# A change to a kernel

A Trainium2 kernel in Tile. Each change is traced through the code before it is run; then its result is given, and at the end why.

## The inputs

From the reference program:

~~~python
D_MODEL = 1024
BATCH = 1
SEQ = 256
DEPTH = 2
N_A = (DEPTH + 1) // 2
N_B = DEPTH // 2
HEAD_DIM = 64
A_GROUPS = 3
A_HEADS_PER_GROUP = 5
A_HEADS = A_GROUPS * A_HEADS_PER_GROUP
A_WIDTH = A_HEADS * HEAD_DIM
DILATED_PATTERNS = ((128, 1), (512, 4), (2048, 16))
QUERY_BLOCK = 128
ROT_DIM = HEAD_DIM // 4
ROPE_THETA = 500000.0
NEG_INF = -1e30
CHUNK = 128
GMLP_HALF = 2 * D_MODEL
GMLP_GROUPS = 8
N_EXPERT_GROUPS = 4
EXPERTS_PER_GROUP = 4
N_EXPERTS = N_EXPERT_GROUPS * EXPERTS_PER_GROUP
TOP_K_INNER = 2
D_EXPERT = 256
EPS = 1e-6
kernel_name = "hybrid_dilated_attn_gmlp_hmoe_encoder"
_drawn_inputs = setup_inputs
def setup_inputs(seed: int = 0) -> dict:
    key = jax.random.key(seed)
    ks = jax.random.split(key, 24)
    f32 = jnp.float32
    def nrm(k, shape, fan_in, s=1.0):
        return jax.random.normal(k, shape, f32) * (s * fan_in ** -0.5)
    def gain(k, shape):
        return 1.0 + 0.02 * jax.random.normal(k, shape, f32)
    D = D_MODEL
    return {
        "x": jax.random.normal(ks[0], (BATCH, SEQ, D), f32),
        "c": jax.random.normal(ks[1], (BATCH, D), f32),
        "norm_mix": gain(ks[2], (DEPTH, D)),
        "norm_ffn": gain(ks[3], (DEPTH, D)),
        "w_ada": nrm(ks[4], (DEPTH, D, 6 * D), D, 0.5),
        "b_ada": 0.01 * jax.random.normal(ks[5], (DEPTH, 6 * D), f32),
        "a_w_qkv": nrm(ks[6], (N_A, D, 3 * A_WIDTH), D),
        "a_w_o": nrm(ks[7], (N_A, A_WIDTH, D), A_WIDTH),
        "b_w_in": nrm(ks[8], (N_B, D, 2 * GMLP_HALF), D),
        "b_v_gain": gain(ks[9], (N_B, GMLP_HALF)),
        "b_w_s": nrm(ks[10], (N_B, GMLP_GROUPS, CHUNK, CHUNK), CHUNK),
        "b_b_s": 1.0 + 0.01 * jax.random.normal(ks[11], (N_B, GMLP_GROUPS, CHUNK), f32),
        "b_w_o": nrm(ks[12], (N_B, GMLP_HALF, D), GMLP_HALF),
        "r_w_group": nrm(ks[13], (DEPTH, D, N_EXPERT_GROUPS), D),
        "r_b_group": 0.01 * jax.random.normal(ks[14], (DEPTH, N_EXPERT_GROUPS), f32),
        "r_w_expert": nrm(ks[15], (DEPTH, N_EXPERT_GROUPS, D, EXPERTS_PER_GROUP), D),
        "r_b_expert": 0.01 * jax.random.normal(ks[16], (DEPTH, N_EXPERT_GROUPS, EXPERTS_PER_GROUP), f32),
        "e_w_gate": nrm(ks[17], (DEPTH, N_EXPERTS, D, D_EXPERT), D),
        "e_w_up": nrm(ks[18], (DEPTH, N_EXPERTS, D, D_EXPERT), D),
        "e_w_down": nrm(ks[19], (DEPTH, N_EXPERTS, D_EXPERT, D), D_EXPERT),
        "final_norm": gain(ks[20], (D,)),
    }
def setup_inputs(seed=0):
    import zlib
    import numpy as np
    out = dict(_drawn_inputs(seed))
    spreads = {}
    factors = {'norm_mix': 4.728,
     'norm_ffn': 3.771,
     'b_ada': 2.864,
     'b_v_gain': 8.0,
     'b_b_s': 8.0,
     'r_b_group': 5.013,
     'r_b_expert': 8.0,
     'final_norm': 2.951}
    for name, (base, spread) in spreads.items():
        noise = np.random.default_rng([zlib.crc32(name.encode()), seed]).standard_normal(out[name].shape)
        drawn = base * np.exp(spread * noise) if base else spread * noise
        out[name] = __import__('jax').numpy.asarray(drawn.astype(out[name].dtype))
    for name, factor in factors.items():
        out[name] = (out[name] * factor).astype(out[name].dtype)
    return out
~~~

## The kernel

This version passes the check below. Parts that the changes do not touch are left out, as marked.

~~~python
from contextlib import ExitStack
import concourse.bass as bass
import concourse.tile as tile
from concourse import mybir
from concourse._compat import with_exitstack
F32 = mybir.dt.float32
F32R = mybir.dt.float32r
BF16 = mybir.dt.bfloat16
I32 = mybir.dt.int32
U32 = mybir.dt.uint32
AF = mybir.ActivationFunctionType
OP = mybir.AluOpType
AX = mybir.AxisListType
PSUM = bass.MemoryType.PSUM
P = 128
D = 1024
T = 256
DC = D // P
NB = T // P
NH = 15
HD = 64
NE = 16
CAP = 64
# ... lines 24 to 29 stand in the diff
def encoder(ctx: ExitStack, tc: tile.TileContext, a: dict, out: bass.AP, dbg=None):
# ... lines 31 to 42 stand in the diff
        return t
    def bank(name, shape=(P, 512)):
        return ps.tile(list(shape), F32, name=name, tag="b", bufs=4)
    def bank2(name, shape=(P, 1024)):
        return ps.tile(list(shape), F32, name=name, tag="s", bufs=2)
    mm = nc.tensor.matmul
    V, S, G = nc.vector, nc.scalar, nc.gpsimd
    def rows(src, n):
        return bass.AP(tensor=src.tensor, offset=src.offset, ap=[[0, P], [1, n]])
    X = [const.tile([P, D], F32, name=f"X{b}") for b in range(NB)]
    cact = const.tile([P, D], F32, name="cact")
    for b in range(NB):
        nc.sync.dma_start(X[b], a["x"][b * P:(b + 1) * P, :])
    nc.scalar.dma_start(cact, rows(a["c"], D))
    cst = const.tile([P, C_N], F32, name="cst")
    nc.scalar.dma_start(cst, a["cst"])
    cols = const.tile([P, K_N], F32, name="cols")
    nc.scalar.dma_start(cols, a["cols"])
    wr = const.tile([P, 2, DC, 32], F32, name="wr")
# ... lines 62 to 64 left out
    ident = cst[:, C_ID:C_ID + P]
    iota = cst[:, C_IOTA:C_IOTA + CAP]
    iota4 = cst[:, C_I4:C_I4 + 4]
    junk = const.tile([P, D], BF16, name="junk")
    nhalf = const.tile([P, 1], F32, name="nhalf")
# ... lines 70 to 74 left out
    zeros = const.tile([P, 512], BF16, name="zeros")
# ... lines 76 to 95 left out
    def gains(l, f, j0, j1):
# ... lines 97 to 102 left out
        for j in [slice(j0, j1)]:
# ... lines 104 to 106 left out
            V.tensor_tensor(b[:, j], modc[l][:, o(sh)], cols[:, o(kb + sh)], op=OP.add)
    def row_gate(l, f):
        c0 = 40 if f else 16
        col = sm.tile([P, DC], F32, name="gcol")
        V.tensor_tensor(col, modc[l][:, c0:c0 + 8], cols[:, K_B + 48 * l + c0:K_B + 48 * l + c0 + 8], op=OP.add)
        g = const.tile([P, D], F32, name=f"gt{l}{f}", tag="gt", bufs=2)
        for h in range(2):
            p = bank("pgt", (P, 4, P))
            for j in range(4):
                nc.tensor.transpose(p[:, j, :], col[:, 4 * h + j:4 * h + j + 1].to_broadcast([P, P]), ident)
            S.activation(g[:, h * 512:(h + 1) * 512], p.rearrange("p a b -> p (a b)"), AF.Copy)
        gt[l, f] = g
    def ada(n):
        for _ in range(n):
            if ada_next[0] >= 48:
                return
            l, i = divmod(ada_next[0], 24)
            ada_next[0] += 1
            w = load("wada", a["w_ada"][l, i])
            for h, c in enumerate(ada_cols(l, i)):
                V.scalar_tensor_tensor(junk, w[:, h * D:(h + 1) * D], 1.0, cact, op0=OP.mult, op1=OP.mult,
# ... lines 128 to 147 stand in the diff
            p = bank("ptr", (P, 4, P))
# ... lines 149 to 250 stand in the diff
            for g in range(3):
                i = 3 * h + g
# ... lines 253 to 269 stand in the diff
                PT[h] = big("PT", (P, 6, T))
            e = prob.pop(s)
            for u in range(2):
                p = bank("pP", (P, 3, P))
# ... lines 274 to 284 stand in the diff
                c = i // 2
                if i % 2 == 0:
                    pav[c] = bank("pav", (P, T))
                r = slice((i % 2) * HD, (i % 2) * HD + HD)
                for kb in range(NB):
                    mm(pav[c][r, :], VV[:, kb, i * HD:(i + 1) * HD], PT[h][:, 2 * POS[g] + kb, :],
# ... lines 291 to 433 stand in the diff
        xlo = big("xlo", (P, NB, D), F32R)
        hT = big("hT", (P, DC, T))
        for b in range(NB):
            r = rstd_of(X[b], b)
            V.tensor_scalar_mul(xnf[:, b, :], X[b], r)
            def evac(b, h, p):
                for j in range(4):
                    k = 4 * h + j
                    o = hT[:, k, b * P:(b + 1) * P]
                    if j % 2:
                        S.activation(o, p[:, j, :], AF.Identity, bias=bb[:, k:k + 1], scale=g[:, k:k + 1])
                    else:
                        V.tensor_scalar(o, p[:, j, :], g[:, k:k + 1], bb[:, k:k + 1], op0=OP.mult, op1=OP.add)
            transpose_rows(xnf[:, b, :], b, evac)
        for b in range(NB):
            S.activation(xhi[:, b, :], xnf[:, b, :], AF.Copy)
            G.tensor_tensor(xlo[:, b, :], xnf[:, b, :], xhi[:, b, :].bitcast(F32), op=OP.subtract)
        pl = bank("pl", (P, T))
        for k in range(DC):
# ... lines 453 to 459 stand in the diff
            nc.tensor.transpose(pt[:, b, :], lt[:, b * P:(b + 1) * P], ident)
        L = sm.tile([P, NB, 32], F32, name="L", bufs=1)
        V.tensor_reduce(L, pt.rearrange("p b (t c) -> p b c t", t=4), axis=AX.X, op=OP.add)
        rbl = rb[:, None, 20 * l:20 * l + 20].to_broadcast([P, NB, 20])
        V.tensor_tensor(LG[:, :, 0:4], L[:, :, 0:4], rbl[:, :, 0:4], op=OP.add)
        V.tensor_tensor(L[:, :, 4:20], L[:, :, 4:20], rbl[:, :, 4:20], op=OP.add)
        m8 = sm.tile([P, 2, NB, 8], F32, name="m8", bufs=1)
        i8 = sm.tile([P, 2, NB, 8], U32, name="i8", bufs=1)
        for b in range(NB):
            V.max(m8[:, 0, b, :], LG[:, b, :])
        for b in range(NB):
            V.max_index(i8[:, 0, b, :], m8[:, 0, b, :], LG[:, b, :])
        fi = sm.tile([P, 3, NB], F32, name="fi", bufs=1)
        V.tensor_copy(fi[:, 0, :], i8[:, 0, :, 0])
        ohg = sm.tile([P, NB, 4], F32, name="ohg", bufs=1)
        i4 = iota4[:, None, :].to_broadcast([P, NB, 4])
        V.tensor_tensor(ohg, i4, fi[:, 0, :, None].to_broadcast([P, NB, 4]), op=OP.is_equal)
        tmp = sm.tile([P, NB, 4, 4], F32, name="tmp", bufs=1)
        for b in range(NB):
            V.tensor_tensor(tmp[:, b], L[:, b, 4:20].rearrange("p (g e) -> p e g", e=4),
                            ohg[:, b, None, :].to_broadcast([P, 4, 4]), op=OP.mult)
# ... lines 481 to 501 left out
        V.tensor_tensor(rk, pr, af, op=OP.mult)
# ... lines 503 to 540 left out
        V.scalar_tensor_tensor(nx, mc[:, 0, :], 3 * CAP + 0.5, mc[:, 1, :], op0=OP.is_gt, op1=OP.add)
        self_ = sel.rearrange("p b e c -> p b (e c)")
        sgf = sg.rearrange("p b e c -> p b (e c)")
        xeT, wts, pgu = {}, {}, {}
        def gather(q, part=None):
            if not part:
                xeT[q] = big("xeT", (P, DC, T))
            for h in range(4) if part is None else (2 * part, 2 * part + 1):
                p = bank("pg", (P, 2, T))
                for u in range(2):
                    d = 2 * h + u
                    for b in range(NB):
                        for xi, x_ in enumerate((xhi, xlo)):
                            mm(p[:, u, :], x_[:, b, d * P:(d + 1) * P], self_[:, b, q * T:(q + 1) * T],
                               start=(b == 0 and xi == 0), stop=(b == 1 and xi == 1), skip_group_check=True)
                for u in range(2):
                    d = 2 * h + u
                    if u:
                        S.activation(xeT[q][:, d, :], p[:, u, :], AF.Identity, bias=bb[:, d:d + 1],
                                     scale=g[:, d:d + 1])
                    else:
                        V.tensor_scalar(xeT[q][:, d, :], p[:, u, :], g[:, d:d + 1], bb[:, d:d + 1],
# ... lines 563 to 569 stand in the diff
            for e in range(2):
                wts[p][e] = load("wdn", a["e_dn"][l, 2 * p + e], (P, 2, D))
        def gate_up(p, o, x, c0, k0, k1):
            for k in range(k0, k1):
                for e in range(2):
                    mm(o[e * CAP:(e + 1) * CAP, :], x[:, k, c0 + e * CAP:c0 + (e + 1) * CAP],
                       wts[p][e, k // 4][:, (k % 4) * 512:(k % 4 + 1) * 512], start=(k == 0), stop=(k == 7),
                       skip_group_check=True)
        def slots(src):
            t = bank("pst", (P, T))
            for b in range(NB):
# ... lines 581 to 591 stand in the diff
        def turn(s):
# ... lines 593 to 603 stand in the diff
                    for e in range(2):
                        mm(t[e * CAP:(e + 1) * CAP, :], at[:, f, e * CAP:(e + 1) * CAP],
                           wts[p][e][:, f, n * 512:(n + 1) * 512], start=(f == 0), stop=(f == 1),
                           skip_group_check=True)
                sl = slice(n * 512, (n + 1) * 512)
                S.activation(hi[:, sl], t, AF.Copy)
                V.tensor_tensor(lo[:, sl], t, hi[:, sl].bitcast(F32), op=OP.subtract)
            return hi, lo
        y = [bank2("y") for b in range(NB)]
        def scatter(st, Y, first, last):
            for b in range(NB):
                for xi in range(2):
                    for n in range(2):
                        mm(y[b][:, n * 512:(n + 1) * 512], st[:, b * P:(b + 1) * P],
                           Y[xi][:, n * 512:(n + 1) * 512], start=(first and xi == 0),
                           stop=(last and xi == 1), skip_group_check=True)
        def extra(p):
            v = nc.values_load(nx[0:1, p:p + 1], min_val=0, max_val=3)
            with tc.If(v > 0):
                rx = sm.tile([P, NB, 2], F32, name="rx", bufs=1)
# ... lines 624 to 631 stand in the diff
                        V.tensor_tensor(gx[:, b], sx[:, b].bitcast(F32),
# ... lines 633 to 639 stand in the diff
                            for xi, x_ in enumerate((xhi, xlo)):
                                mm(t, x_[:, b, d * P:(d + 1) * P], sxf[:, b, :], start=(b == 0 and xi == 0),
                                   stop=(b == 1 and xi == 1))
                        V.tensor_scalar(xe[:, d, :], t, g[:, d:d + 1], bb[:, d:d + 1], op0=OP.mult, op1=OP.add)
                    gs_, st = slots(lambda b: gxf[:, b, :])
                    o = bank("pgux")
                    gate_up(p, o, xe, 0, 0, 8)
                    scatter(st, down(p, turn(activate(o, gs_))), False, False)
        gather(0)
        nxt = slots(lambda b: sgf[:, b, 0:P])
        for b in range(NB):
            for n in range(2):
# ... lines 652 to 660 stand in the diff
                nxt = slots(lambda b: sgf[:, b, (p + 1) * P:(p + 2) * P])
            if p < 6:
                gather(p // 2 + 1, p % 2)
            at = turn(act)
# ... lines 665 to 683 stand in the diff
    for b in range(NB):
        r = rstd_of(X[b], b)
        o = big("o", (P, D))
        V.scalar_tensor_tensor(o, X[b], r, fn, op0=OP.mult, op1=OP.mult)
        nc.sync.dma_start(out[b * P:(b + 1) * P, :], o)
def _layout(np, i):
    f = lambda n: np.asarray(i[n])
    ada = f("w_ada").transpose(0, 2, 1).reshape(2, 6, DC, P, D)
    tiles = []
    for s in (0, 3):
        tiles.append(np.stack([ada[:, s], ada[:, s + 1]], axis=3))
        tiles.append(ada[:, s + 2].reshape(2, 4, 2, P, D).transpose(0, 1, 3, 2, 4))
    w_ada = np.concatenate(tiles, axis=1).reshape(2, 24, P, 2 * D)
    perm = [g * 5 + h for h in range(5) for g in range(3)]
    qkv = f("a_w_qkv")[0].reshape(D, 3, NH, HD)[:, :, perm, :].reshape(DC, P, 3, NH * HD)
    w_qk = qkv[:, :, 0:2].reshape(DC, P, 2 * NH * HD)
    w_v = qkv[:, :, 2].reshape(4, 2, P, NH * HD).transpose(0, 2, 1, 3)
    w_o = f("a_w_o")[0].reshape(NH, HD, D)[perm].reshape(NH * HD, D)
    w_in = f("b_w_in")[0].reshape(2, 4, P, 2, 4, 512)
    w_in = w_in[:, :, :, ::-1].transpose(3, 4, 0, 2, 1, 5).reshape(16, P, 2048)
    w_s = f("b_w_s")[0].transpose(2, 0, 1)
    b_wo = f("b_w_o")[0].reshape(8, 2, P, D).transpose(0, 2, 1, 3)
    gu = np.stack([f("e_w_gate"), f("e_w_up")], axis=3).reshape(2, NE, 2, 4, P, 512)
    e_gu = gu.transpose(0, 1, 2, 4, 3, 5).reshape(2, NE, 2, P, 2048)
    e_dn = f("e_w_down").reshape(2, NE, 2, P, D).transpose(0, 1, 3, 2, 4).reshape(2, NE, P, 2048)
# ... lines 709 to 716 left out
    cst = np.zeros((P, C_N), np.float32)
# ... lines 718 to 729 left out
    mask = np.where(ok, np.float32(0), np.float32(NEG)).reshape(NB, P, 768).transpose(1, 0, 2)
    r = dict(x=f("x")[0], c=f("c"), w_ada=w_ada, w_qk=w_qk, w_v=w_v, w_o=w_o, w_in=w_in, w_s=w_s,
             b_s=f("b_b_s").reshape(1, D), b_wo=b_wo, e_gu=e_gu, e_dn=e_dn, w_r=w_r, rb=rb, cols=cols, cst=cst,
             mask=mask, final_norm=f("final_norm").reshape(1, D))
# ... lines 734 to 746 left out
~~~

## The check

Each version is built for the chip and then run in the instruction-level simulator with its race detector on. The run must end, and the outputs must be finite and agree with the reference within bounds. A version can fail by a data race, a semaphore race, a deadlock, NaN or inf, wrong values, a read of memory that it has not written, or a refusal by the build. The simulator fills memory that was never written with NaN and refuses most reads of bytes that still belong to an earlier tile. Tile gives a tile its slot at its first write; tiles of one tag take their slots in the order in which the code first writes them, while other ready work may be reordered; a deadlock over slots is found when the kernel is built.

## Change 1, to the kernel above

~~~diff
--- before.py
+++ after.py
@@ -24,6 +24,7 @@
 NEG = -1e30
 EPS = 1e-6
 POS = (0, 2, 1)
+W8, W4, K1 = 18, 4, 10
 C_ID, C_TRI, C_IOTA, C_I4, C_COS, C_SIN, C_N = 0, 128, 256, 320, 324, 340, 356
 K_B, K_NORM, K_VG, K_N = 0, 96, 128, 144
 @with_exitstack
@@ -31,12 +32,21 @@
     nc = tc.nc
     ctx.enter_context(tc.manual_schedule())
     const = ctx.enter_context(tc.tile_pool(name="const", bufs=1))
-    w8 = ctx.enter_context(tc.tile_pool(name="w8", bufs=16))
-    w4 = ctx.enter_context(tc.tile_pool(name="w4", bufs=2))
+    w8 = ctx.enter_context(tc.tile_pool(name="w8", bufs=W8))
+    w4 = ctx.enter_context(tc.tile_pool(name="w4", bufs=W4))
+    k1 = ctx.enter_context(tc.tile_pool(name="k1", bufs=K1))
     sm = ctx.enter_context(tc.tile_pool(name="sm", bufs=3))
     ps = ctx.enter_context(tc.tile_pool(name="ps", bufs=1, space=PSUM))
     def big(name, shape=(P, 2048), dt=F32):
         return w8.tile(list(shape), dt, name=name, tag="w8")
+    def mid(name, shape=(P, D), dt=F32):
+        return w4.tile(list(shape), dt, name=name, tag="w4")
+    def small(name, shape=(P, T), dt=F32):
+        return k1.tile(list(shape), dt, name=name, tag="k1")
+    def warm(n):
+        p = bank("warm")
+        for _ in range(n):
+            mm(p, zeros[:, 0:P], zeros, start=True, stop=True)
     def load(name, src, shape=(P, 2048)):
         t = big(name, shape)
         nc.sync.dma_start(t, src)
@@ -128,20 +138,16 @@
                                        accum_out=modc[l][:, c:c + 1])
             if i == 7 and l > 0:
                 gains(l, 0, 0, 8)
-            elif i == 11:
-                row_gate(l, 0)
             elif i == 19:
                 gains(l, 1, 0, 8)
-            elif i == 23:
-                row_gate(l, 1)
     def ada_to(n):
         ada(n - ada_next[0])
-    def rstd_of(src, b, square=True):
-        ss = sm.tile([P, 1], F32, name="ss")
-        S.activation(junk, src, AF.Square, accum_out=ss)
+    def rstd_of(src, b):
+        ss = sm.tile([P, 2], F32, name="ss")
+        S.activation(junk, src, AF.Square, scale=1.0 / 32.0, accum_out=ss[:, 0:1])
+        V.tensor_scalar_add(ss[:, 1:2], ss[:, 0:1], EPS)
         r = sm.tile([P, 1], F32, name="rstd")
-        G.tensor_scalar(r, ss, 1.0 / D, EPS, op0=OP.mult, op1=OP.add)
-        G.tensor_tensor(r, r, nhalf, op=OP.pow)
+        G.tensor_tensor(r, ss[:, 1:2], nhalf, op=OP.pow)
         return r
     def transpose_rows(xn, b, evac):
         for h in range(2):
@@ -149,102 +155,107 @@
             for j in range(4):
                 nc.tensor.transpose(p[:, j, :], xn[:, (4 * h + j) * P:(4 * h + j + 1) * P], ident)
             evac(b, h, p)
-    def split(w, n):
-        hi = w4.tile([P, D], F32R, name="whi")
-        lo = w4.tile([P, D], F32R, name="wlo")
-        S.activation(hi[:, :n], w, AF.Copy)
-        V.tensor_tensor(lo[:, :n], w, hi[:, :n].bitcast(F32), op=OP.subtract)
+    def split(w, n, eng, m=P):
+        hi, lo = mid("whi", dt=F32R), mid("wlo", dt=F32R)
+        S.activation(hi[:m, :n], w, AF.Copy)
+        eng.tensor_tensor(lo[:m, :n], w, hi[:m, :n].bitcast(F32), op=OP.subtract)
         return hi, lo
     def residual(y, g, b):
+        t = mid("rt")
         for n in range(2):
             sl = slice(n * 512, (n + 1) * 512)
-            t = sm.tile([P, 512], F32, name="rt", bufs=2)
-            V.tensor_tensor(t, y[:, sl], g[:, sl], op=OP.mult)
-            V.tensor_tensor(X[b][:, sl], X[b][:, sl], t, op=OP.add)
+            V.tensor_tensor(t[:, sl], y[:, sl], g[:, sl], op=OP.mult)
+            (V if n else G).tensor_tensor(X[b][:, sl], X[b][:, sl], t[:, sl], op=OP.add)
+    def three(x, w):
+        return ((x[0], w[0]), (x[0], w[1]), (x[1], w[0]))
     def attention():
         xnT = big("xnT", (P, DC, T))
         for b in range(NB):
             r = rstd_of(X[b], b)
-            xn = big("xn", (P, D))
+            xn = mid("xn")
             V.tensor_scalar_mul(xn, X[b], r)
             def evac(b, h, p):
                 S.activation(xnT[:, 4 * h:4 * h + 4, b * P:(b + 1) * P], p, AF.Copy)
             transpose_rows(xn, b, evac)
-        hhi = big("hhi", (P, DC, T), F32R)
-        hlo = big("hlo", (P, DC, T), F32R)
+        hx = (big("hhi", (P, DC, T), F32R), big("hlo", (P, DC, T), F32R))
         pq = {(b, n): bank("pq") for b in range(NB) for n in range(2)}
         pk = [bank2("pk") for b in range(NB)]
         def acc(b, n):
             return pq[b, n][:, :480] if n < 2 else pk[b][:, (n - 2) * 512:(n - 2) * 512 + 480]
+        def project(o, j, w):
+            for b in range(NB):
+                for i, (x_, w_) in enumerate(three(hx, w)):
+                    for n in range(2):
+                        mm(o(b, n), x_[:, j, b * P:(b + 1) * P], w_[:, n * 480:(n + 1) * 480],
+                           start=(j == 0 and i == 0), stop=(j == 7 and i == 2))
         for j in range(DC):
             ada(1)
             gains(0, 0, j, j + 1)
             g, bb = GS[0, 0]
-            h = sm.tile([P, T], F32, name="hj", bufs=2)
+            h = small("hj")
             V.tensor_scalar(h, xnT[:, j, :], g[:, j:j + 1], bb[:, j:j + 1], op0=OP.mult, op1=OP.add)
-            S.activation(hhi[:, j, :], h, AF.Copy)
-            V.tensor_tensor(hlo[:, j, :], h, hhi[:, j, :].bitcast(F32), op=OP.subtract)
+            S.activation(hx[0][:, j, :], h, AF.Copy)
+            V.tensor_tensor(hx[1][:, j, :], h, hx[0][:, j, :].bitcast(F32), op=OP.subtract)
             w = load("wqk", a["w_qk"][j], (P, 1920))
             for u in range(2):
-                hi, lo = split(w[:, u * 960:(u + 1) * 960], 960)
-                for b in range(NB):
-                    for xi, (x_, ws) in enumerate(((hhi, (hi, lo)), (hlo, (hi,)))):
-                        for wi, w_ in enumerate(ws):
-                            for n in range(2):
-                                mm(acc(b, 2 * u + n), x_[:, j, b * P:(b + 1) * P], w_[:, n * 480:(n + 1) * 480],
-                                   start=(j == 0 and xi == 0 and wi == 0), stop=(j == 7 and xi == 1))
+                ws = split(w[:, u * 960:(u + 1) * 960], 960, V if u else G)
+                project(lambda b, n: acc(b, 2 * u + n), j, ws)
+        wv = {0: load("wv", a["w_v"][0], (P, 2, 960))}
+        vs = {0: split(wv[0][:, 0, :], 960, G)}
         QK = [big("QK", (P, 30, HD)) for b in range(NB)]
-        for b in range(NB):
-            qf = QK[b].rearrange("p h d -> p (h d)")
-            for n in range(4):
-                if n % 2:
-                    V.tensor_copy(qf[:, n * 480:(n + 1) * 480], acc(b, n))
-                else:
-                    S.activation(qf[:, n * 480:(n + 1) * 480], acc(b, n), AF.Copy)
+        for u in range(2):
+            for b in range(NB):
+                qf = QK[b].rearrange("p h d -> p (h d)")
+                for n in (2 * u, 2 * u + 1):
+                    if n % 2:
+                        V.tensor_copy(qf[:, n * 480:(n + 1) * 480], acc(b, n))
+                    else:
+                        S.activation(qf[:, n * 480:(n + 1) * 480], acc(b, n), AF.Copy)
         pv = {(b, n): bank("pv") for b in range(NB) for n in range(2)}
         VV = big("VV", (P, NB, 960))
-        wv = None
+        QT = [big("QT", (P, 8, T)) for _ in range(2)]
+        def rope(b):
+            r1, r2 = QK[b][:, :, 0:8], QK[b][:, :, 8:16]
+            cos = cst[:, None, C_COS + 8 * b:C_COS + 8 * b + 8].to_broadcast([P, 30, 8])
+            sin = cst[:, None, C_SIN + 8 * b:C_SIN + 8 * b + 8].to_broadcast([P, 30, 8])
+            t = mid("rope", (P, 4, 30, 8))
+            V.tensor_tensor(t[:, 0], r1, cos, op=OP.mult)
+            V.tensor_tensor(t[:, 1], r2, sin, op=OP.mult)
+            V.tensor_tensor(t[:, 2], r2, cos, op=OP.mult)
+            V.tensor_tensor(t[:, 3], r1, sin, op=OP.mult)
+            V.tensor_tensor(r1, t[:, 0], t[:, 1], op=OP.subtract)
+            V.tensor_tensor(r2, t[:, 2], t[:, 3], op=OP.add)
+        def turn_qk(b, u):
+            p = bank2("pT", (P, 8, P))
+            for c in range(8):
+                w = P if c < 7 else HD
+                src = QK[b].rearrange("p h d -> p (h d)")[:, u * 960 + c * P:u * 960 + c * P + w]
+                nc.tensor.transpose(p[:w, c, :], src, ident)
+            sl = slice(b * P, (b + 1) * P)
+            S.activation(QT[u][:, 0:7, sl], p[:, 0:7, :], AF.Copy)
+            V.tensor_copy(QT[u][:HD, 7, sl], p[:HD, 7, :])
         for j in range(DC):
-            if j % 2 == 0:
-                wv = load("wv", a["w_v"][j // 2], (P, 2, 960))
-            hi, lo = split(wv[:, j % 2, :], 960)
-            for b in range(NB):
-                for xi, (x_, ws) in enumerate(((hhi, (hi, lo)), (hlo, (hi,)))):
-                    for wi, w_ in enumerate(ws):
-                        for n in range(2):
-                            mm(pv[b, n][:, :480], x_[:, j, b * P:(b + 1) * P], w_[:, n * 480:(n + 1) * 480],
-                               start=(j == 0 and xi == 0 and wi == 0), stop=(j == 7 and xi == 1))
-            if j in (1, 2):
-                b = j - 1
-                r1, r2 = QK[b][:, :, 0:8], QK[b][:, :, 8:16]
-                cos = cst[:, None, C_COS + 8 * b:C_COS + 8 * b + 8].to_broadcast([P, 30, 8])
-                sin = cst[:, None, C_SIN + 8 * b:C_SIN + 8 * b + 8].to_broadcast([P, 30, 8])
-                t = sm.tile([P, 4, 30, 8], F32, name="rope", bufs=1)
-                V.tensor_tensor(t[:, 0], r1, cos, op=OP.mult)
-                V.tensor_tensor(t[:, 1], r2, sin, op=OP.mult)
-                V.tensor_tensor(t[:, 2], r2, cos, op=OP.mult)
-                V.tensor_tensor(t[:, 3], r1, sin, op=OP.mult)
-                V.tensor_tensor(r1, t[:, 0], t[:, 1], op=OP.subtract)
-                V.tensor_tensor(r2, t[:, 2], t[:, 3], op=OP.add)
+            if j + 1 < DC:
+                if (j + 1) % 2 == 0:
+                    wv[j + 1] = load("wv", a["w_v"][(j + 1) // 2], (P, 2, 960))
+                vs[j + 1] = split(wv[(j + 1) // 2 * 2][:, (j + 1) % 2, :], 960, G)
+            project(lambda b, n: pv[b, n][:, :480], j, vs.pop(j))
+            if j < 2:
+                rope(j)
+            elif 3 <= j < 7:
+                turn_qk((j - 3) % 2, (j - 3) // 2)
+            if j % 2:
+                ada(1)
         mask = load("mask", a["mask"], (P, NB, 768))
-        QT = [big("QT", (P, 8, T)) for _ in range(2)]
-        for b in range(NB):
-            for u in range(2):
-                p = bank2("pT", (P, 8, P))
-                for c in range(8):
-                    w = P if c < 7 else HD
-                    src = QK[b].rearrange("p h d -> p (h d)")[:, u * 960 + c * P:u * 960 + c * P + w]
-                    nc.tensor.transpose(p[:w, c, :], src, ident)
-                sl = slice(b * P, (b + 1) * P)
-                S.activation(QT[u][:, 0:7, sl], p[:, 0:7, :], AF.Copy)
-                V.tensor_copy(QT[u][:HD, 7, sl], p[:HD, 7, :])
         for b in range(NB):
             for n in range(2):
-                S.activation(VV[:, b, n * 480:(n + 1) * 480], pv[b, n][:, :480], AF.Copy)
-        ohi = big("ohi", (P, 8, T), F32R)
-        olo = big("olo", (P, 8, T), F32R)
-        pav = {}
-        PT, prob = {}, {}
+                o = VV[:, b, n * 480:(n + 1) * 480]
+                if n:
+                    V.tensor_copy(o, pv[b, n][:, :480])
+                else:
+                    S.activation(o, pv[b, n][:, :480], AF.Copy)
+        ox = (big("ohi", (P, 8, T), F32R), big("olo", (P, 8, T), F32R))
+        pav, PT, prob, tot = {}, {}, {}, {}
         def score(s):
             h, qb = divmod(s, 2)
             p = bank2("pS")
@@ -253,17 +264,18 @@
                 r = slice((i % 2) * HD, (i % 2) * HD + HD)
                 mm(p[:, POS[g] * T:(POS[g] + 1) * T], QT[0][r, i // 2, qb * P:(qb + 1) * P], QT[1][r, i // 2, :],
                    start=True, stop=True)
-            e = big("prob", (P, 768))
-            V.tensor_tensor(e, p[:, :768], mask[:, qb, :], op=OP.add)
-            mx = sm.tile([P, 1], F32, name="mx")
-            V.tensor_reduce(mx, e, axis=AX.X, op=OP.max)
-            V.tensor_scalar_mul(mx, mx, -0.125)
-            tot = sm.tile([P, 1], F32, name="tot")
-            S.activation(e, e, AF.Exp, bias=mx, scale=0.125, accum_out=tot)
+            return p
+        def soften(s, p):
+            e = mid("prob", (P, 768))
+            mn = sm.tile([P, 1], F32, name="mn")
+            V.tensor_tensor_reduce(e, p[:, :768], mask[:, s % 2, :], -0.125, -NEG, OP.add, OP.min, mn)
+            tot[s] = sm.tile([P, 1], F32, name="tot")
+            S.activation(e, e, AF.Exp, bias=mn, scale=-1.0, accum_out=tot[s])
+            prob[s] = e
+        def normalise(s):
             ri = sm.tile([P, 1], F32, name="ri")
-            V.reciprocal(ri, tot)
-            G.tensor_scalar(e, e, ri, None, op0=OP.mult)
-            prob[s] = e
+            V.reciprocal(ri, tot.pop(s))
+            V.tensor_scalar_mul(prob[s], prob[s], ri)
         def turn(s):
             h, qb = divmod(s, 2)
             if qb == 0:
@@ -274,11 +286,7 @@
                 for c in range(3):
                     k = (3 * u + c) * P
                     nc.tensor.transpose(p[:, c, :], e[:, k:k + P], ident)
-                o = PT[h][:, 3 * u:3 * u + 3, qb * P:(qb + 1) * P]
-                if u:
-                    V.tensor_copy(o, p)
-                else:
-                    S.activation(o, p, AF.Copy)
+                S.activation(PT[h][:, 3 * u:3 * u + 3, qb * P:(qb + 1) * P], p, AF.Copy)
         def values(h):
             for g in range(3):
                 i = 3 * h + g
@@ -291,143 +299,170 @@
                        start=(kb == 0), stop=(kb == NB - 1), skip_group_check=True)
                 if i % 2 == 1 or i == NH - 1:
                     w = P if i % 2 else HD
-                    S.activation(ohi[:w, c, :], pav[c][:w, :], AF.Copy)
-                    V.tensor_tensor(olo[:w, c, :], pav[c][:w, :], ohi[:w, c, :].bitcast(F32), op=OP.subtract)
-        score(0)
-        for s in range(10):
-            if s + 1 < 10:
-                score(s + 1)
-            turn(s)
-            if s % 2:
-                values(s // 2)
+                    S.activation(ox[0][:w, c, :], pav[c][:w, :], AF.Copy)
+                    V.tensor_tensor(ox[1][:w, c, :], pav[c][:w, :], ox[0][:w, c, :].bitcast(F32), op=OP.subtract)
+        wo = {}
+        def load_wo(i):
+            if i < 3:
+                wo[i] = load("wo", a["w_o"][2 * i * P:(2 * i + 2) * P, :].rearrange("(k p) d -> p k d", p=P), (P, 2, D))
+            else:
+                wo[i] = big("wo", (P, 2, D))
+                nc.sync.dma_start(wo[i][:, 0, :], a["w_o"][6 * P:7 * P, :])
+                nc.sync.dma_start(wo[i][:HD, 1, :], a["w_o"][7 * P:7 * P + HD, :])
+        def split_wo(c):
+            m = P if c < 7 else HD
+            return split(wo[c // 2][:m, c % 2, :], D, G, m)
+        for s in range(13):
+            if s < 10:
+                p = score(s)
+            if 2 <= s < 12:
+                turn(s - 2)
+            if 1 <= s < 11:
+                normalise(s - 1)
+            if s < 10:
+                soften(s, p)
+            if s >= 4 and s % 2 == 0:
+                values((s - 4) // 2)
+            if s in (6, 10):
+                load_wo(s // 4 - 1)
+        row_gate(0, 0)
+        y = [bank2("y") for b in range(NB)]
+        ws = {0: split_wo(0)}
+        for c in range(8):
+            m = P if c < 7 else HD
+            if c + 1 < 8:
+                if c + 1 in (4, 6):
+                    load_wo((c + 1) // 2)
+                ws[c + 1] = split_wo(c + 1)
+            if c < 7:
+                for b in range(NB):
+                    proj_out(y, b, ox, ws[c], c, m, c == 0, False)
             ada(1)
-        y = [bank2("y") for b in range(NB)]
-        wo = None
-        for c in range(8):
-            w = P if c < 7 else HD
-            if c == 7:
-                wo = load("wo", a["w_o"][c * P:c * P + w, :], (w, D))
-                wc = wo
-            else:
-                if c % 2 == 0:
-                    wo = load("wo", a["w_o"][c * P:(c + 1 + (c < 6)) * P, :].rearrange("(k p) d -> p k d", p=P),
-                              (P, 2 if c < 6 else 1, D))
-                wc = wo[:, c % 2, :]
-            hi = w4.tile([P, D], F32R, name="whi")
-            lo = w4.tile([P, D], F32R, name="wlo")
-            S.activation(hi[:w], wc, AF.Copy)
-            V.tensor_tensor(lo[:w], wc, hi[:w].bitcast(F32), op=OP.subtract)
-            for b in range(NB):
-                for xi, (x_, ws) in enumerate(((ohi, (hi, lo)), (olo, (hi,)))):
-                    for wi, w_ in enumerate(ws):
-                        for n in range(2):
-                            mm(y[b][:, n * 512:(n + 1) * 512], x_[:w, c, b * P:(b + 1) * P],
-                               w_[:w, n * 512:(n + 1) * 512],
-                               start=(c == 0 and xi == 0 and wi == 0), stop=(c == 7 and xi == 1))
-        ada_to(12)
-        for b in range(NB):
+        for b in range(NB):
+            proj_out(y, b, ox, ws[7], 7, HD, False, True)
             residual(y[b], gt[0, 0], b)
+    def proj_out(y, b, x, w, c, m, first, last):
+        for i, (x_, w_) in enumerate(three(x, w)):
+            for n in range(2):
+                mm(y[b][:, n * 512:(n + 1) * 512], x_[:m, c, b * P:(b + 1) * P], w_[:m, n * 512:(n + 1) * 512],
+                   start=(first and i == 0), stop=(last and i == 2))
     def gating():
         g, bb = GS[1, 0]
-        hhi = big("hhi", (P, DC, T), F32R)
-        hlo = big("hlo", (P, DC, T), F32R)
+        hx = (big("hhi", (P, DC, T), F32R), big("hlo", (P, DC, T), F32R))
         for b in range(NB):
             r = rstd_of(X[b], b)
-            xn = big("xn", (P, D))
+            xn = mid("xn")
             V.tensor_scalar_mul(xn, X[b], r)
             def evac(b, h, p):
+                t = mid("hk", (P, 4, P))
                 for j in range(4):
                     k = 4 * h + j
-                    t = sm.tile([P, P], F32, name="hk")
-                    V.tensor_scalar(t, p[:, j, :], g[:, k:k + 1], bb[:, k:k + 1], op0=OP.mult, op1=OP.add)
-                    o = hhi[:, k, b * P:(b + 1) * P]
-                    S.activation(o, t, AF.Copy)
-                    V.tensor_tensor(hlo[:, k, b * P:(b + 1) * P], t, o.bitcast(F32), op=OP.subtract)
+                    if j % 2:
+                        S.activation(t[:, j, :], p[:, j, :], AF.Identity, bias=bb[:, k:k + 1], scale=g[:, k:k + 1])
+                    else:
+                        V.tensor_scalar(t[:, j, :], p[:, j, :], g[:, k:k + 1], bb[:, k:k + 1],
+                                        op0=OP.mult, op1=OP.add)
+                o = hx[0][:, 4 * h:4 * h + 4, b * P:(b + 1) * P]
+                S.activation(o, t, AF.Copy)
+                V.tensor_tensor(hx[1][:, 4 * h:4 * h + 4, b * P:(b + 1) * P], t, o.bitcast(F32), op=OP.subtract)
             transpose_rows(xn, b, evac)
+        win, ws = {}, {}
+        def fetch(i):
+            if i < 32:
+                t = i // 2
+                if i % 2 == 0:
+                    win[t] = load("win", a["w_in"][t])
+                ws[i] = split(win[t][:, (i % 2) * D:(i % 2 + 1) * D], D, G if i % 2 else V)
+                if i % 2:
+                    del win[t]
         vv = [big("vv") for b in range(NB)]
+        st = [sm.tile([P, 4, 6], F32, name="bst") for b in range(NB)]
+        fetch(0)
         for n in range(4):
             pv = [bank("pvv") for b in range(NB)]
-            for kk in range(2):
-                w = load("win", a["w_in"][2 * n + kk])
-                for k2 in range(2):
-                    hi, lo = split(w[:, k2 * D:(k2 + 1) * D], D)
-                    for k in range(2):
-                        kc = 4 * kk + 2 * k2 + k
-                        for b in range(NB):
-                            for xi, (x_, ws) in enumerate(((hhi, (hi, lo)), (hlo, (hi,)))):
-                                for wi, w_ in enumerate(ws):
-                                    mm(pv[b], x_[:, kc, b * P:(b + 1) * P], w_[:, k * 512:(k + 1) * 512],
-                                       start=(kc == 0 and xi == 0 and wi == 0), stop=(kc == 7 and xi == 1))
-                ada(1)
+            for q in range(4):
+                i = 4 * n + q
+                fetch(i + 1)
+                w = ws.pop(i)
+                for k in range(2):
+                    kc = 2 * q + k
+                    for b in range(NB):
+                        for u, (x_, w_) in enumerate(three(hx, w)):
+                            mm(pv[b], x_[:, kc, b * P:(b + 1) * P], w_[:, k * 512:(k + 1) * 512],
+                               start=(kc == 0 and u == 0), stop=(kc == 7 and u == 2))
             for b in range(NB):
                 S.activation(vv[b][:, n * 512:(n + 1) * 512], pv[b], AF.Gelu)
+                V.bn_stats(st[b][:, n, :], vv[b][:, n * 512:(n + 1) * 512])
+            ada(1)
+        for b in range(NB):
+            mv = sm.tile([P, 2], F32, name="bmv")
+            V.bn_aggr(mv, st[b].rearrange("p a b -> p (a b)"))
+            r = sm.tile([P, 2], F32, name="lrs")
+            V.tensor_scalar_add(r[:, 0:1], mv[:, 1:2], EPS)
+            G.tensor_tensor(r[:, 1:2], r[:, 0:1], nhalf, op=OP.pow)
+            V.tensor_scalar(vv[b], vv[b], mv[:, 0:1], r[:, 1:2], op0=OP.subtract, op1=OP.mult)
         wsb = load("wsb", a["w_s"], (P, 8, P))
-        bsb = load("bsb", rows(a["b_s"], D), (P, 8, P))
-        uT = [big("uT", (P, 8, T)) for _ in range(2)]
-        for n in range(4):
-            pu = [bank("pu", (P, 2, T)) for _ in range(2)]
-            for kk in range(2):
-                w = load("win", a["w_in"][8 + 2 * n + kk])
-                for k2 in range(2):
-                    hi, lo = split(w[:, k2 * D:(k2 + 1) * D], D)
-                    for k in range(2):
-                        kc = 4 * kk + 2 * k2 + k
-                        for f in range(4):
-                            for wi, (w_, xs) in enumerate(((hi, (hhi, hlo)), (lo, (hhi,)))):
-                                for xi, x_ in enumerate(xs):
-                                    mm(pu[f // 2][:, f % 2, :], w_[:, k * 512 + f * P:k * 512 + (f + 1) * P],
-                                       x_[:, kc, :], start=(kc == 0 and wi == 0 and xi == 0 and f % 2 == 0),
-                                       stop=(kc == 7 and wi == 1), skip_group_check=True)
-                ada(1)
-            for u in range(2):
-                c = 4 * n + 2 * u
-                S.activation(uT[c // 8][:, c % 8:c % 8 + 2, :], pu[u], AF.Gelu)
-            if n == 0:
-                for b in range(NB):
-                    st = sm.tile([P, 4, 6], F32, name="bst")
-                    for q in range(4):
-                        V.bn_stats(st[:, q, :], vv[b][:, q * 512:(q + 1) * 512])
-                    mv = sm.tile([P, 2], F32, name="bmv")
-                    V.bn_aggr(mv, st.rearrange("p a b -> p (a b)"))
-                    r = sm.tile([P, 1], F32, name="lrs")
-                    G.tensor_scalar(r, mv[:, 1:2], EPS, None, op0=OP.add)
-                    G.tensor_tensor(r, r, nhalf, op=OP.pow)
-                    V.tensor_scalar(vv[b], vv[b], mv[:, 0:1], r, op0=OP.subtract, op1=OP.mult)
-        y = [bank2("y") for b in range(NB)]
+        bsb = mid("bsb", (P, 8, P))
+        nc.sync.dma_start(bsb, rows(a["b_s"], D))
+        gx = ([big("ghi", (P, 8, T), F32R) for _ in range(2)], [big("glo", (P, 8, T), F32R) for _ in range(2)])
+        uT = {}
         def gate_chunk(c):
             p = bank("pvs", (P, T))
             for b in range(NB):
                 mm(p[:, b * P:(b + 1) * P], vv[b][:, c * P:(c + 1) * P], wsb[:, c // 2, :], start=True, stop=True)
-            t = sm.tile([P, NB, P], F32, name="gch")
+            t = small("gch", (P, NB, P))
             V.scalar_tensor_tensor(t, p.rearrange("p (b q) -> p b q", b=NB), cols[:, K_VG + c:K_VG + c + 1],
                                    bsb[:, c // 2:c // 2 + 1, :].to_broadcast([P, NB, P]), op0=OP.mult, op1=OP.add)
             tf = t.rearrange("p b q -> p (b q)")
-            V.tensor_tensor(tf, tf, uT[c // 8][:, c % 8, :], op=OP.mult)
-            ghi = sm.tile([P, T], F32R, name="ghi")
-            glo = sm.tile([P, T], F32R, name="glo")
-            S.activation(ghi, tf, AF.Copy)
-            V.tensor_tensor(glo, tf, ghi.bitcast(F32), op=OP.subtract)
-            return ghi, glo
-        nxt = gate_chunk(0)
-        w = None
+            V.tensor_tensor(tf, tf, uT[c // 4][:, c % 4, :], op=OP.mult)
+            hi = gx[0][c // 8][:, c % 8, :]
+            S.activation(hi, tf, AF.Copy)
+            V.tensor_tensor(gx[1][c // 8][:, c % 8, :], tf, hi.bitcast(F32), op=OP.subtract)
+        for n in range(4):
+            pu = [bank("pu", (P, 2, T)) for _ in range(2)]
+            for q in range(4):
+                i = 16 + 4 * n + q
+                fetch(i + 1)
+                w = ws.pop(i)
+                for k in range(2):
+                    kc = 2 * q + k
+                    for f in range(4):
+                        for u, (x_, w_) in enumerate(three(hx, w)):
+                            mm(pu[f // 2][:, f % 2, :], w_[:, k * 512 + f * P:k * 512 + (f + 1) * P], x_[:, kc, :],
+                               start=(kc == 0 and u == 0 and f % 2 == 0), stop=(kc == 7 and u == 2),
+                               skip_group_check=True)
+                if n > 0:
+                    gate_chunk(4 * (n - 1) + q)
+            uT[n] = mid("uT", (P, 4, T))
+            for u in range(2):
+                S.activation(uT[n][:, 2 * u:2 * u + 2, :], pu[u], AF.Gelu)
+            ada(1)
+        y = [bank2("y") for b in range(NB)]
+        wo, ws = {}, {}
+        def fetch_o(c):
+            if c < 16:
+                if c % 2 == 0:
+                    wo[c // 2] = load("bwo", a["b_wo"][c // 2], (P, 2, D))
+                ws[c] = split(wo[c // 2][:, c % 2, :], D, G if c % 2 else V)
+        fetch_o(0)
         for c in range(16):
-            ghi, glo = nxt
-            if c % 2 == 0:
-                w = load("bwo", a["b_wo"][c // 2], (P, 2, D))
-            hi, lo = split(w[:, c % 2, :], D)
-            if c + 1 < 16:
-                nxt = gate_chunk(c + 1)
-            for b in range(NB):
-                for xi, (x_, ws) in enumerate(((ghi, (hi, lo)), (glo, (hi,)))):
-                    for wi, w_ in enumerate(ws):
-                        for n in range(2):
-                            mm(y[b][:, n * 512:(n + 1) * 512], x_[:, b * P:(b + 1) * P],
-                               w_[:, n * 512:(n + 1) * 512],
-                               start=(c == 0 and xi == 0 and wi == 0), stop=(c == 15 and xi == 1))
-        ada_to(36)
-        for b in range(NB):
+            fetch_o(c + 1)
+            if c == 0:
+                gate_chunk(12)
+            if 2 <= c < 5:
+                gate_chunk(11 + c)
+            xg = (gx[0][c // 8], gx[1][c // 8])
+            for b in range(NB):
+                if c < 15:
+                    proj_out(y, b, xg, ws[c], c % 8, P, c == 0, False)
+            if c in (6, 8, 10, 12):
+                ada(1)
+            if c == 13:
+                row_gate(1, 0)
+        for b in range(NB):
+            proj_out(y, b, xg, ws[15], 7, P, False, True)
             residual(y[b], gt[1, 0], b)
-    def experts(l):
+    def experts(l, fill):
         g, bb = GS[l, 1]
         xnf = big("xnf", (P, NB, D))
         xhi = big("xhi", (P, NB, D), F32R)
@@ -453,7 +488,7 @@
             q = k % 4
             mm(pl[q * 32:(q + 1) * 32, :], wr[:, l, k, :], hT[:, k, :], start=(k < 4), stop=(k >= 4),
                skip_group_check=True)
-        lt = sm.tile([P, T], F32, name="lt", bufs=1)
+        lt = small("lt")
         S.activation(lt, pl, AF.Copy)
         pt = bank("plt", (P, NB, P))
         for b in range(NB):
@@ -563,7 +598,6 @@
                                         op0=OP.mult, op1=OP.add)
         def weights(p):
             wts[p] = {}
-            pgu[p] = bank("pgu")
             for k2 in range(2):
                 for e in range(2):
                     wts[p][e, k2] = load("wgu", a["e_gu"][l, 2 * p + e, k2])
@@ -581,11 +615,11 @@
                 nc.tensor.transpose(t[:, b * P:(b + 1) * P], src(b), ident)
             gs_ = sm.tile([P, 1], F32, name="gs", bufs=4)
             S.activation(junk[:, :T], t, AF.Copy, accum_out=gs_)
-            st = sm.tile([P, T], F32R, name="ST", bufs=4)
+            st = small("ST", dt=F32R)
             V.tensor_scalar(st, t, 0.0, None, op0=OP.is_gt)
             return gs_, st
         def activate(o, gs_):
-            s = sm.tile([P, T], F32, name="silu", bufs=2)
+            s = small("silu")
             S.activation(s, o[:, 0:T], AF.Silu)
             V.scalar_tensor_tensor(s, o[:, T:2 * T], gs_, s, op0=OP.mult, op1=OP.mult)
             return s
@@ -593,11 +627,11 @@
             t = bank("pat", (P, 2, P))
             for f in range(2):
                 nc.tensor.transpose(t[:, f, :], s[:, f * P:(f + 1) * P], ident)
-            o = sm.tile([P, 2, P], F32, name="atT", bufs=2)
+            o = small("atT", (P, 2, P))
             V.tensor_copy(o, t)
             return o
         def down(p, at):
-            hi, lo = w4.tile([P, D], F32R, name="whi"), w4.tile([P, D], F32R, name="wlo")
+            hi, lo = mid("yhi", dt=F32R), mid("ylo", dt=F32R)
             for n in range(2):
                 t = bank("pd")
                 for f in range(2):
@@ -624,8 +658,8 @@
                 V.tensor_copy(rx, rk[:, :, 2 * p:2 * p + 2])
                 with tc.For_i(0, v, 1):
                     V.tensor_scalar_add(rx, rx, -float(CAP))
-                    sx = sm.tile([P, NB, 2, CAP], F32R, name="sx", bufs=1)
-                    gx = sm.tile([P, NB, 2, CAP], F32, name="gx", bufs=1)
+                    sx = small("sx", (P, NB, 2, CAP), F32R)
+                    gx = small("gx", (P, NB, 2, CAP))
                     for b in range(NB):
                         V.tensor_tensor(sx[:, b], iota[:, None, :].to_broadcast([P, 2, CAP]),
                                         rx[:, b, :, None].to_broadcast([P, 2, CAP]), op=OP.is_equal)
@@ -633,7 +667,7 @@
                                         gf[:, b, 2 * p:2 * p + 2, None].to_broadcast([P, 2, CAP]), op=OP.mult)
                     sxf = sx.rearrange("p b e c -> p b (e c)")
                     gxf = gx.rearrange("p b e c -> p b (e c)")
-                    xe = big("xe", (P, DC, P))
+                    xe = mid("xe", (P, DC, P))
                     for d in range(DC):
                         t = bank("pgx", (P, P))
                         for b in range(NB):
@@ -652,9 +686,10 @@
                 mm(y[b][:, n * 512:(n + 1) * 512], zeros[:, 0:P], zeros, start=True, stop=False,
                    skip_group_check=True)
         prev = None
+        weights(0)
         for p in range(8):
             gs_, st = nxt
-            weights(p)
+            pgu[p] = bank("pgu")
             gate_up(p, pgu[p], xeT[p // 2], (p % 2) * P, 0, 8)
             act = activate(pgu[p], gs_)
             if p + 1 < 8:
@@ -665,19 +700,22 @@
             if prev:
                 scatter(*prev, False, False)
             prev = (st, down(p, at))
+            if p < 7:
+                weights(p + 1)
+            ada(fill[p])
             extra(p)
+            if p == 5:
+                row_gate(l, 1)
         scatter(*prev, False, True)
         for b in range(NB):
             residual(y[b], gt[l, 1], b)
     attention()
     if dbg: dbg("X_attn", X)
-    ada_to(32)
-    experts(0)
+    experts(0, (2, 2, 2, 2, 1, 1, 1, 1))
     if dbg: dbg("X_moe0", X)
     gating()
     if dbg: dbg("X_gate", X)
-    ada_to(48)
-    experts(1)
+    experts(1, (1, 1, 1, 1, 0, 0, 0, 0))
     if dbg: dbg("X_moe1", X)
     fn = const.tile([P, D], F32, name="fn", tag="gt", bufs=2)
     nc.scalar.dma_start(fn, rows(a["final_norm"], D))
~~~

### Trace

1. The diff in order.
 - Constants: `W8, W4, K1 = 18, 4, 10`. Pool w8 goes from 16 to 18 slots of 8 KiB. Pool w4 becomes one tag of 4 slots of 4 KiB. Pool k1 is new, 10 slots of 1 KiB. `mid`, `small` and an uncalled `warm` are added.
 - `ada` loses its `row_gate` calls. `rstd_of` uses a [P,2] `ss`. `split` takes an engine and a row count. `residual` uses one mid.
 - Attention: V weights are split one step ahead, the turns of QK move into the V loop, softmax uses `tensor_tensor_reduce`, and wo loads and splits are rearranged.
 - Gating: `fetch`, `bsb` and `uT` in w4, `gx` in w8, `fetch_o`, and later `row_gate(1, 0)`.
 - Experts: small and mid tiles; `xe` in w4; `weights(0)` before the loop, `weights(p + 1)` and `ada(fill[p])` before `extra(p)`; `row_gate(l, 1)` at p == 5.

2. Space before. w8 is 131072. w4, as tags whi and wlo, is 16384. Const holds X 8192, cact 4096, cst 1424, cols 576, wr 2048, junk 2048, zeros 1024 and gt 8192, which is 27600. In sm: rt 4096, hj 2048, rope 3840, hk 1536, gch, ghi and glo 9216, lt 1024, ST 4096, silu 2048, atT 2048, sx and gx 2048, which is 32000. The sum is 207056. The Trainium skill's SBUF page leaves about 208 KiB (212992) usable, so at most 5936 bytes hold everything unlisted. After: w8 147456, w4 16384, k1 10240 and const 27600 make 201680, and the listed sm tiles are gone, so the total falls by 5376. Space closes.

3. `rstd_of`: the scale 1/32 is squared to 1/1024, so the sum is the mean square. V adds EPS and G raises to nhalf. All operands are in SBUF and each is written before it is read. This closes.

4. Attention, w4. In the V loop vs[j] and vs[j+1] take 4 slots. `rope(j)` comes after `project` of j, whose two slots then come free. Softmax: turn(s-2) precedes soften(s), so at most prob[s-2], prob[s-1] and prob[s] overlap. Turn(s-2) follows normalise(s-2) of the previous trip. `values((s - 4) // 2)` at s=4 is values(0), after turns 0, 1 and 2; at s=12 it is values(4), after turn 9.

5. Softmax values. With scale -0.125, e is -(score+mask)/8, and mn is its minimum from a start of 1e30. `scale=-1.0, bias=mn` gives exp((s-max)/8). The argument order is read as scale, initial value, op0, op1, accumulator; the Trainium skill does not say. Under that reading the values agree.

6. wo. s=6 gives load_wo(0) and s=10 gives load_wo(1). c+1=4 loads 2 and c+1=6 loads 3. Chunk 7 is split with m=64 from rows that the DMA wrote, and `proj_out` reads `:m`. This closes.

7. The `ada` counter. Attention does 8 in the first loop, 4 in the V loop and 8 in the output loop, so 20. Item 19 makes GS[0,1]. `row_gate(0, 0)` needs items 8 to 11, done. experts(0) adds 12, so 32, and item 31 makes GS[1,0]. Gating adds 4+4+4, so 44, with item 43 for GS[1,1]. experts(1) adds 4, so 48. The data order closes.

8. Gating, w4. Can `bsb` and `uT` starve the splits? With bsb and uT[0] held, two slots remain. ws[i+1] waits for the matmuls of i, which need only ws[i]. At i=23 the split of 24 takes ws[23]'s slots, gate_chunk(3) releases uT[0], then Gelu writes uT[1]. At c=0 bsb, uT[3] and ws[0] fill four. fetch_o(1) waits for proj_out(0), and gate_chunk(12)'s matmuls ahead of it on PE need only vv, wsb and a free bank. Chunks 13 to 15 come at c=2, 3 and 4. There is no cycle.

9. PSUM. The four "b" banks and two "s" pairs fill eight. At p == 5 `row_gate` finds pgu[5] already read. pu's two groups per bank keep a single `start` at f%2==0, and the Trainium skill's PSUM page says a later group overwrites where the bits are clear. This closes.

10. Experts, w4 and k1. In `extra`, prev holds two mids, xe one, and yhi with ylo two. xe is last read by gate_up, before `down`, so four suffice. k1 peaks near eight of ten.

11. Experts, w8: which tiles are live at the end of trip p=0? First, where do `sel` and `sg` stand? Their allocation lines are left out. By their views they hold NB × 16 × 64 elements. The parallel tiles are sx (F32R) and gx (F32), and sgf is transposed with the F32 ident into an F32 bank, so 2048 × 4 = 8192 bytes each. Step 2 leaves 5936 bytes outside w8 in the passing version, so neither fits elsewhere. Both take w8 slots.

12. The count at p=0, after `down(0)`:
 - xhi and xlo: read by later gathers and by `extra`, 2.
 - sel: read by gather(1,1) at p=1, 1.
 - sg: read by later `slots`, 1.
 - xeT[0]: read by gate_up(1), `xeT[p // 2]`, 1.
 - xeT[1]: first written by `gather(p // 2 + 1, p % 2)` at p=0, 1.
 - wts[0]: 4 wgu and 2 wdn. `extra(0)` still calls `gate_up(p, o, xe, 0, 0, 8)` and `down(p, ...)`, 6.
 - wts[1]: `weights(p + 1)` writes 4+2, read at p=1, 6.
 The total is 18, exactly W8.

13. Next comes `ada(fill[p])` with fill[0]=2 and the counter at 20, so it emits `w = load("wada", ...)`, a nineteenth w8 tile. Can any of the 18 be released first? The earliest last readers are those of wts[0], inside `extra(0)`. That code is in `with tc.If(v > 0)`, a block that cannot interleave with outside instructions and that follows ada in the code. ada's V instruction reads w and stands before the block on V, so V reaches the block only after wada is loaded. wada waits for wts[0], wts[0] waits for the block, and the block waits for ada. The cycle is closed.

14. Could the old code meet this? There `weights(p)` stood at the start of the trip, `extra` ended it, and ada ran outside experts. The count was 4+2+6 plus xe, 13 of 16. The early prefetch costs six, and two new slots and moving xe cover `extra` exactly, with nothing for wada.

15. Weighing. The riskiest values item is the operand order of `tensor_tensor_reduce`, which is only possible. The slot cycle at experts(0), p=0 holds on any schedule that keeps ada before the If block, and it is met while the kernel is built, before any value exists. It leans on sel and sg being in w8, which the byte sum supports. The forecast is a deadlock over w8 slots.

Verdict before the run: it deadlocks (chance of passing: 12 in 100).

### Result

The version deadlocked.

~~~text
DeadlockException: Deadlock detected!
Tile wada_1530 (needed by I-1531, InstDMACopy from kernel.py::52) is waiting for a slot of tag 'w8' of pool 'w8' (bufs=18); all of that tag's slots are held by sel_1338, sg_1359, wdn_1443, wdn_1445, wdn_1526, wdn_1528, wgu_1435, wgu_1437, wgu_1439, wgu_1441, wgu_1518, wgu_1520, wgu_1522, wgu_1524, xeT_1379, xeT_1474, xhi_1232, xlo_1233.
If the tiles on a line above must be live at the same time, raise bufs= for their tag or give some of them another tag.
  line 781, in kernel: with tile.TileContext(nc) as tc:
~~~

## Trying a fix

Steps 11 to 13 already found it. The message's eighteen holders are step 12's: xhi, xlo, sel, sg, two xeT, eight wgu, four wdn; wada_1530 is the nineteenth, requested by `ada(fill[p])`. A repair must request wada before `weights(p + 1)` fills the tag.

~~~diff
--- before.py
+++ after.py
@@ -701,7 +701,7 @@
                 scatter(*prev, False, False)
             prev = (st, down(p, at))
+            ada(fill[p])
             if p < 7:
                 weights(p + 1)
-            ada(fill[p])
             extra(p)
             if p == 5:
~~~

With the swap, at most twelve w8 tiles are live when `ada` asks, so two wada fit. Their readers on V stand before the If block and need nothing from it, so the last of the six prefetched tiles get those slots and the count returns to exactly 18. No bytes are added. Later trips count 17 or 18. What remains is what the deadlock hid: w4 inside `extra`, where prev, xe, yhi and ylo share four slots, and the softmax operand order. Chance of passing: 80 in 100.

The patched version deadlocked.

~~~text
DeadlockException: Deadlock detected!
Tile xe_1574 (needed by I-1552, BassTileConditionalBlock from kernel.py::656) is waiting for a slot of tag 'w4' of pool 'w4' (bufs=4); only 2 of that tag's slots are held (by yhi_1502, ylo_1503), but this control-flow block can't start until as many are free as its body uses.
If the tiles on a line above must be live at the same time, raise bufs= for their tag or give some of them another tag.
  line 781, in kernel: with tile.TileContext(nc) as tc:
~~~

### A second try, on top of the first

The first fault is gone: the message is at another tag, w4, a fault that the w8 deadlock hid. The If block around `extra` starts only when as many `w4` slots are free as its body uses. Its body takes three mids: `xe = mid("xe", (P, DC, P))` and the yhi and ylo of `down`. yhi_1502 and ylo_1503 are held by `prev`, whose scatter comes only in the next trip, so of `bufs=4` two are free. Step 10 let yhi or ylo reuse xe's slot inside the block, but the start condition grants no such reuse. Moving xe from w8 into w4 set this off. A repair must supply a fifth w4 slot. Returning xe to w8 would not do, since 18 of its slots are held there at p=0.

~~~diff
--- before.py
+++ after.py
@@ -25,5 +25,5 @@
 EPS = 1e-6
 POS = (0, 2, 1)
-W8, W4, K1 = 18, 4, 10
+W8, W4, K1 = 18, 5, 10
 C_ID, C_TRI, C_IOTA, C_I4, C_COS, C_SIN, C_N = 0, 128, 256, 320, 324, 340, 356
 K_B, K_NORM, K_VG, K_N = 0, 96, 128, 144
~~~

With five slots, two held by `prev` leave the three that the body uses. The slot costs 4096 bytes; step 2 found 5376 saved, so 1280 remain saved against the passing version. In k1 the body uses sx, gx, ST, silu and atT, five tiles, beside two held ST, so ten suffice; in w8 it takes none. The PSUM banks are drained before the block as before. The remaining risk is values, chiefly the operand order of `tensor_tensor_reduce`, or a race not yet reached. Chance of passing: 77 in 100.

The patched version passed the check.

The run confirms the swap and the fifth w4 slot together; W4 alone was not run, nor the patched version on a chip. The patch cures both faults and adds no order beyond need. It costs 4096 bytes, and the wada loads now stand ahead of the prefetch. Both tries say too strictly what a repair "must" do. By the printed lines, `ada(fill[p])` after `extra(p)` would also avoid the w8 cycle, and a scatter of `prev` before the block, or a tag of its own for `xe`, would also leave the block its w4 slots. "Later trips count 17 or 18" is false: p=5 counts 16, p=6 counts 15 and p=7 has no prefetch. The block's three mids come from printed lines.

## Why change 1 failed

Two rules decide the case, and both come from the messages and the code.

When all slots of its tag are held, a tile waits for one until an earlier tile of its tag has had its last use. The kernel before the change was protected because no `wada` was requested inside the expert loop, and `weights(p)` came only after the previous trip's `extra` had let its six tiles go.

A conditional block starts only when each tag that has slots for all the tiles its body uses has one free for each of them that does not hold a slot yet. Order inside the body does not help at its start: `xe` counts beside yhi and ylo, although its last reader precedes them. Before the change whi and wlo were two tags of two slots each, so with one of each held by `prev` one of each stayed free, and `xe` was in w8, which had room. One shared tag of four slots with `xe` added removed that margin. The first deadlock hid this second one.

With W4 at 4, swapping the adjacent calls of `extra` and `ada` would not pass, since `prev` holds two mids at the block in either order.

On a chip. The build stops while the instructions are being ordered, so no program exists and nothing reaches a chip.

The trace in hindsight. The forecast was right, and steps 11 to 13 decided it. Step 11 rested on left-out allocation lines, and the message confirms it. Step 13's V order is inference that the message does not print.

Step 10 is false in "so four suffice" for w4: it counted live tiles inside `extra` and missed the block's start condition, as the first try's run shows. Its "k1 peaks near eight of ten" is loose: under the same condition the printed lines give seven, two `ST` held outside and five tiles in the body. The conclusion that ten suffice holds.

Step 5 guessed the argument order of `tensor_tensor_reduce`; the patched version keeps that line and passes, which settles it for the simulator.

To carry over. When a prefetch is moved ahead of a conditional block that still reads the current weights, count the tag's live tiles at each allocation between the prefetch and that block, including loads hidden in helpers such as `ada`. When tiles are moved to another tag that has slots for all the tiles the block's body uses of it, add those of them that hold no slot yet to what is held at its start, without counting on reuse inside the body.
